# A change to a kernel

A Trainium2 kernel in raw Bass. Each change is traced through the code before it is run; then its result is given, and at the end why.

## The inputs

From the reference program:

~~~python
D_MODEL = 1024
BATCH = 1
SEQ = 1024
DEPTH = 2
N_MIXERS = 2
PLE_DIM = 256
CONV_DIM = D_MODEL
CONV_WIDTH = 31
HEAD_DIM = 64
HEADS_PER_GROUP = 8
DILATION_GROUPS = ((128, 1), (512, 4), (2048, 16))
N_GROUPS = len(DILATION_GROUPS)
QKV_DIM = N_GROUPS * HEADS_PER_GROUP * HEAD_DIM
ATTN_OUT_DIM = HEADS_PER_GROUP * HEAD_DIM
BLOCK = 128
ROPE_THETA = 500000.0
ROT_DIM = HEAD_DIM // 4
EPS = 1e-6
NEG_INF = -1e30
N_CONV_LAYERS = (DEPTH + 1) // 2
N_ATTN_LAYERS = DEPTH // 2
OUT_SCALE = (2.0 * DEPTH) ** -0.5
PLE_SCALE = 0.5
DEPTH_2 = 1
GRID_W = 64
NA_HEADS = 8
NA_HEAD_DIM = 64
NA_WIDTH = NA_HEADS * NA_HEAD_DIM
NA_ROWS = 8
NA_COLS = 16
RET_HEADS = 4
RET_QK_DIM = 64
RET_V_DIM = 2 * RET_QK_DIM
RET_QK_WIDTH = RET_HEADS * RET_QK_DIM
RET_V_WIDTH = RET_HEADS * RET_V_DIM
RET_CHUNK = 128
ROPE_BASE = 10000.0
MIX_WIDTH = NA_WIDTH + RET_V_WIDTH
IN_WIDTH = 3 * NA_WIDTH + 2 * RET_QK_WIDTH + 2 * RET_V_WIDTH
D_FF = 4 * D_MODEL
NEG = -1e30
F32 = jnp.float32
def setup_inputs(seed=0):
    out = dict(first_inputs(seed))
    for name, value in second_inputs(seed + 1).items():
        if name != "x":
            out[name + "_2"] = value
    return out
def setup_inputs(seed=0):
    import zlib
    import numpy as np
    out = dict(_drawn_inputs(seed))
    spreads = {}
    factors = {'norm_g': 8.0,
     'conv_dw_b': 6.37,
     'conv_ln_g': 8.0,
     'conv_ln_b': 8.0,
     'attn_q_norm': 8.0,
     'attn_k_norm': 8.0,
     'ple_norm_g': 64.0,
     'na_rpb_2': 200.0,
     'ret_norm_gain_2': 51.17,
     'norm_mix_2': 10.303,
     'norm_mlp_2': 51.744,
     'norm_final_2': 19.182}
    for name, (base, spread) in spreads.items():
        noise = np.random.default_rng([zlib.crc32(name.encode()), seed]).standard_normal(out[name].shape)
        drawn = base * np.exp(spread * noise) if base else spread * noise
        out[name] = __import__('jax').numpy.asarray(drawn.astype(out[name].dtype))
    for name, factor in factors.items():
        out[name] = (out[name] * factor).astype(out[name].dtype)
    return out
~~~

## The kernel

This version passes the check below. Parts that the changes do not touch are left out, as marked.

~~~python
from collections import defaultdict
from contextlib import ExitStack, contextmanager
import concourse.bass as bass
from concourse import mybir
F32 = mybir.dt.float32
F32R = mybir.dt.float32r
I32 = mybir.dt.int32
ALU = mybir.AluOpType
ACT = mybir.ActivationFunctionType
AX = mybir.AxisListType
P = 128
D = 1024
T = 1024
KT = D // P
HALF = 512
# ... lines 16 to 18 left out
HD = 64
ROT_HALF = HD // 8
PAIRS = 4
GROUPS = 3
BLOCKS = T // P
GRID_W = 64
NA_ROWS = 8
RET_HEADS = 4
# ... lines 27 to 29 left out
SCALE = HD**-0.5
# ... lines 31 to 37 left out
POOL_TAPS = 11
# ... lines 39 to 52 left out
NA_KEYS = [(0, 4, False), (0, 4, False), (0, 5, True), (1, 5, True), (2, 5, True), (3, 5, True),
# ... lines 54 to 58 left out
class Tally:
# ... lines 60 to 63 left out
        self.ab = 0
    def now(self, name, back=0):
        at = self.base[name] - back
        for i, per in self.loops:
            at = i * per.get(name, 0) + at
        return at
    def next(self, name, n=1):
        self.base[name] += n
        return self.now(name)
    @contextmanager
    def loop(self, eng, count, **per):
        start = dict(self.base)
        with eng.Fori(0, count) as i:
            self.loops.append((i, per))
            yield i
            self.loops.pop()
        found = {k: v - start.get(k, 0) for k, v in self.base.items() if v != start.get(k, 0)}
        assert found == per, f"one pass raises {found}"
        for k, v in per.items():
            self.base[k] = start.get(k, 0) + count * v
class Region:
    def __init__(self, nc, *spans):
        self.nc, self.spans = nc, [list(s) for s in spans]
    def take(self, name, shape, dt=F32):
        n = 4
        for x in shape[1:]:
            n *= x
        for span in self.spans:
            if span[1] - span[0] >= n:
                at = span[0]
                span[0] += -(-n // 32) * 32
                self.at = at
                return self.nc.alloc_sbuf_tensor_at(name, shape, dt, offset=at)
        raise ValueError(f"no room for {name}")
def build(nc, x, p, positions, vecs, dw, w, wp, rpb, decay, masks, na_masks, rot, mats, diffs, stats_dram, out,
          stop=99):
    with ExitStack() as ctx:
# ... lines 101 to 105 left out
        S = Semaphores()
        N_USE = {0: 32, 1: 40, 2: 80, 3: 92, 4: 116, 5: 124}.get(stop, N_W)
        base = -(-nc.sbuf_base // 64) * 64
        end = nc.sbuf_usable_end
        KB = 1024
        X0, HA0, HB0, W0, M0 = base, base + 32 * KB, base + 96 * KB, base + 160 * KB, base + 184 * KB
# ... lines 112 to 117 left out
        HB = split_pair("HB", HB0, KT)
# ... lines 119 to 130 left out
        free0 = rm.spans[0][0]
# ... lines 132 to 168 left out
        st = ra.take("st", [P, GROUPS, BLOCKS, 2, 2])
        st_x = ra.take("st_x", [P, GROUPS, GROUPS, BLOCKS, 2, 2])
        cw = ra.take("cw", [P, 3, GROUPS * GROUPS * BLOCKS * 2])
        q_root = ra.take("q_root", [P, T])
        at_q = Region(nc, (ra.at, ra.at + 4 * KB))
        sc = [at_q.take(f"sc{i}", [P, 2, 2 * P]) for i in range(2)]
        k_root = ra.take("k_root", [P, T])
        at_k = Region(nc, (ra.at, ra.at + 4 * KB))
        pt = [at_k.take(f"pt{i}", [P, 4 * P]) for i in range(2)]
        YS = split_pair("YS", HB0 + 32 * KB, PAIRS)
        rmix = Region(nc, (HA0, HB0), (free0, end))
        mix = rmix.take("mix", [P, KT, T])
        nqT, nkT, nvT = (rmix.take(n, [P, T]) for n in ("nqT", "nkT", "nvT"))
        nV = rmix.take("nV", [P, BLOCKS, P])
        na_mask = rmix.take("na_mask", [P, NA_ALL + NA_INNER, GRID_W])
        bias = [rmix.take(f"bias{h}", [P, NA_ALL + NA_INNER, GRID_W]) for h in range(2)]
        nO = rmix.take("nO", [P, BLOCKS, 2, HD])
        NK = 5 * P
        nsc = [rmix.take(f"nsc{i}", [P, NK]) for i in range(2)]
        npt = [rmix.take(f"npt{i}", [P, NK]) for i in range(2)]
        nst = rmix.take("nst", [P, 2, 2, BLOCKS])
        rr = Region(nc, (HA0 + 32 * KB, HB0), (free0, end))
        rqT, rkT, rtmp, rcos, rsin = (rr.take(n, [P, T]) for n in ("rqT", "rkT", "rtmp", "rcos", "rsin"))
        rV = rr.take("rV", [P, BLOCKS, P])
        SPAN = T + (BLOCKS - 1) * P
        decay_t = rr.take("decay_t", [P, SPAN])
        sd = rr.take("sd", [P, 2, T])
        d_neg = Region(nc, (rr.at, rr.at + 8 * KB)).take("d_neg", [P, SPAN])
        lg = rr.take("lg", [P, 2, RET_HEADS])
        r_root, r_m1 = (rr.take(n, [P, T]) for n in ("r_root", "r_m1"))
        def lg_col(way, head):
            return lg[:, way, bass.ds(head, 1)]
        p_a, p_b = side("A", HA0), side("B", HB0)
        AB = [ctx.enter_context(nc.psum_tensor(f"ps_{n}", [P, T], F32)) for n in "AB"]
        CD = [ctx.enter_context(nc.psum_tensor(f"ps_{n}", [P, T], F32)) for n in "CD"]
        OC = T - HD
        block = ctx.enter_context(nc.Block())
        UNITS = [(h, b) for h in range(2) for b in range(BLOCKS)]
# ... lines 207 to 227 left out
        def _(sp):
            n = Tally()
            def weight_pair(t):
                for q in range(2):
                    sp.wait_ge(S[f"w_ready{q}"], n.now(f"w_ready{q}"))
                    n.next(f"w_ready{q}")
                    sp.dma_start(w_raw[q][:, :, :], w[t + q]).then_inc(S[f"w_loaded{q}"], 16)
            for q in range(2):
                sp.sem_inc(S[f"w_ready{q}"], 1)
# ... lines 237 to 247 left out
            if stop == 2:
# ... lines 249 to 251 left out
                sp.wait_ge(S["stored"], 16 * PAIRS)
                return
            if stop == 4:
                sp.wait_ge(S["r_out"], RET_HEADS)
# ... lines 256 to 271 left out
        def _(pool):
# ... lines 273 to 275 left out
            def split_lo(q):
                pool.wait_ge(S["w_rounded"], n.next("w_rounded"))
                pool.tensor_tensor(w_lo[q][:, :, :], w_raw[q][:, :, :], w_hi[q][:, :, :].bitcast(F32),
                                   ALU.subtract).then_inc(S[f"w_ready{q}"], 1)
            def split_weights(q):
                pool.wait_ge(S[f"w_loaded{q}"], n.next(f"w_loaded{q}", 16))
                pool.wait_ge(S[f"lin_done{q}"], n.next(f"lin_done{q}"))
# ... lines 283 to 287 left out
            def add_taps(u, part, first=False):
                for j in range(ADD_ENDS[part], ADD_ENDS[part + 1]):
                    if j == 0:
                        pool.wait_ge(S["tap_product"], n.next("tap_product"))
                        if not first:
                            pool.wait_ge(S["y_ready"], n.now("y_ready"))
                            n.next("y_ready")
                    pool.wait_ge(S["tap_product"], n.next("tap_product"))
                    if j > 0:
                        pool.wait_ge(S["pool_tap"], n.now("pool_tap"))
                    pool.tensor_tensor(accp[u][:, :], (tap_out[0] if j == 0 else accp[u])[:, :],
                                       tap_out[(j + 1) % 2][:, :], ALU.add).then_inc(S["pool_tap"], 1)
# ... lines 300 to 322 left out
            with n.loop(pool, (N_USE - W_TILES["conv_in"]) // 2 - 1, w_loaded0=16, w_loaded1=16, lin_done0=1,
                        lin_done1=1, w_rounded=2):
# ... lines 325 to 331 left out
        def _(pe):
            n = Tally()
            def take_ab():
                b = n.ab
                n.ab ^= 1
                pe.wait_ge(S[f"ab_free{b}"], n.now(f"ab_free{b}"))
                n.next(f"ab_free{b}")
                return b
            def take_cd():
                b = n.cd
                n.cd ^= 1
                pe.wait_ge(S[f"cd_free{b}"], n.now(f"cd_free{b}"))
                n.next(f"cd_free{b}")
                return b
            def products(b, q, h, ks, w0=0, first=True, last=True):
                hi, lo = h
                for k in ks:
                    for step, (wt, act) in enumerate(((w_hi[q], hi), (w_hi[q], lo), (w_lo[q], hi))):
                        for c in range(2):
                            cols = slice(c * HALF, (c + 1) * HALF)
                            op = pe.matmul(AB[b][:, cols], wt[:, w0 + k, :], act[:, k, cols],
                                           start=(first and k == ks[0] and step == 0),
                                           stop=(last and k == ks[-1] and step == 2))
                return op
            def linear(q, h, pre=None):
                pe.wait_ge(S[f"w_ready{q}"], n.next(f"w_ready{q}"))
                b = take_ab()
                for k in range(KT):
                    if pre:
                        pre(k)
                    op = products(b, q, h, [k], first=(k == 0), last=(k == KT - 1))
                op.then_inc(S[f"lin_done{q}"], 1)
                return b
# ... lines 365 to 369 left out
            def norm_stats():
                pe.wait_ge(S["ssum_added"], n.next("ssum_added", KT))
                column_sums(ssum, ones, take_cd()).then_inc(S["stats_done"], 1)
            def opening(q, h):
                split = n.base["h_ready"]
                linear(q, h, pre=lambda k: pe.wait_ge(S["h_ready"], split + k + 1))
                n.next("h_ready", KT)
                norm_stats()
            for b in range(2):
                pe.sem_inc(S[f"ab_free{b}"], 1)
# ... lines 380 to 403 left out
            def gated_side(h, p_sb):
                def side_tile(t):
                    pe.wait_ge(S[f"wp_loaded{t}"], n.next(f"wp_loaded{t}", 16))
                    b = take_ab()
                    for k in range(PLE_K):
                        for c in range(2):
                            cols = slice(c * HALF, (c + 1) * HALF)
                            op = pe.matmul(AB[b][:, cols], wp_sb[t][:, k, :], p_sb[k][:, cols],
                                           start=(k == 0), stop=(k == PLE_K - 1))
                    op.then_inc(S["side_done"], 1)
                opening(0, h)
# ... lines 415 to 417 left out
                linear(1, h)
                side_tile(1)
                with n.loop(pe, KT // 2 - 1, w_ready0=1, w_ready1=1, ab_free0=2, ab_free1=2, wp_loaded0=16,
                            wp_loaded1=16):
                    for t in range(2):
                        linear(t, h)
                        side_tile(t)
            if stop < 1:
                return
# ... lines 427 to 469 stand in the diff
                tile = take_ab()
                other = tile ^ 1
                for u in range(BLOCKS + 2):
                    if u < BLOCKS:
                        op = products(tile, q, HA, [u], first=(u == 0), last=(u == KT - 1))
                        if u == KT - 1:
                            op.then_inc(S[f"lin_done{q}"], 1)
                        if u == 0:
                            pe.wait_ge(S["qk_ready"], n.next("qk_ready"))
                            pe.wait_ge(S[f"ab_free{other}"], n.now(f"ab_free{other}"))
                        else:
                            pe.wait_ge(S["scores_out"], n.next("scores_out"))
                        k0, nk, _ = attn_keys(g, u)
                        for h in range(2):
                            rows, at = slice(HD * h, HD * h + HD), h * HALF
                            op = pe.matmul(AB[other][:, at:at + nk * P], qT[rows, u * P:(u + 1) * P],
                                           kT[rows, k0 * P:(k0 + nk) * P], start=True, stop=True)
                        op.then_inc(S["scores_done"], 1)
                    if u == 1:
                        turn(lambda c: vT[:, c * P:(c + 1) * P], BLOCKS)[1].then_inc(S["v_turned"], 1)
                    if 1 <= u <= BLOCKS:
                        pe.wait_ge(S["probs_ready"], n.next("probs_ready"))
                        nk, s = attn_keys(g, u - 1)[1], sc[(u - 1) % 2]
                        slots[u - 1], op = turn(lambda c: s[:, c // nk, c % nk * P:(c % nk + 1) * P], 2 * nk)
                        op.then_inc(S["turned"], 1)
                    if u >= 2:
                        k0, nk, _ = attn_keys(g, u - 2)
                        pe.wait_ge(S["turned_copied"], n.next("turned_copied"))
# ... lines 498 to 503 left out
                        op.then_inc(S["unit_done"], 1)
# ... lines 505 to 508 left out
            def linear_around(q, at, middle):
                pe.wait_ge(S[f"w_ready{q}"], n.next(f"w_ready{q}"))
# ... lines 511 to 513 left out
                products(b, q, HA, range(at, KT), first=False).then_inc(S[f"lin_done{q}"], 1)
# ... lines 515 to 544 left out
            with n.loop(pe, PAIRS - 1, w_ready0=5, w_ready1=5, ab_free0=5, ab_free1=5, cd_free0=17, cd_free1=17,
                        q_sq=3, k_sq=3, qk_ready=3, probs_ready=24, turned_copied=24,
                        scores_out=24, O_scaled=1):
# ... lines 548 to 553 left out
            def out_half(t, half, pre=None):
                if half == 0:
                    pe.wait_ge(S[f"w_ready{t}"], n.next(f"w_ready{t}"))
                b = take_ab()
                for k in range(PAIRS):
                    if pre:
                        pre(k)
                    op = products(b, t, YS, [k], w0=half * PAIRS, first=(k == 0), last=(k == PAIRS - 1))
                op.then_inc(S["half_done"] if half == 0 else S[f"lin_done{t}"], 1)
            out_half(0, 0, ys_ready)
            out_half(0, 1)
            out_half(1, 0)
            out_half(1, 1)
            for t in range(2):
                out_half(t, 0)
                out_half(t, 1)
# ... lines 570 to 598 stand in the diff
                bv = linear(0, HB)
                linear(1, HB)
                evacuated(bv)
                turned, op = turn(lambda c: rtmp[:, c * P:(c + 1) * P], BLOCKS)
                op.then_inc(S["v_turned"], 1)
                v_copied = n.now(f"cd_free{turned}")
                pe.wait_ge(S["rqk_ready"], n.next("rqk_ready"))
                for h in range(2):
                    rows = slice(HD * h, HD * h + HD)
                    slots = []
                    for jt in range(BLOCKS + 1):
                        if jt < BLOCKS:
                            b = take_ab()
                            slots.append(b)
                            for c in range(2):
                                cols = slice(c * HALF, (c + 1) * HALF)
                                op = pe.matmul(AB[b][:, cols], rkT[rows, jt * P:(jt + 1) * P], rqT[rows, cols],
                                               start=True, stop=True)
                            op.then_inc(S["rs_done"], 1)
                        if jt == 1:
                            pe.wait_ge(S[f"cd_free{turned}"], v_copied)
                            out_b = take_cd()
                        if jt >= 1:
                            evacuated(slots[jt - 1])
                            for c in range(2):
                                cols = slice(c * HALF, (c + 1) * HALF)
# ... lines 625 to 631 stand in the diff
                    if h == 0:
                        linear(1, HB)
                        evacuated(bv)
                        turned, op = turn(lambda c: rtmp[:, c * P:(c + 1) * P], BLOCKS)
                        op.then_inc(S["v_turned"], 1)
                        v_copied = n.now(f"cd_free{turned}")
                    pe.wait_ge(S["r_sq_ready"], n.next("r_sq_ready"))
                    column_sums(r_root, ones, take_cd()).then_inc(S["r_var"], 1)
# ... lines 640 to 643 left out
            linear(0, HB, pre=mix_ready)
            linear(1, HB)
            with n.loop(pe, KT // 2 - 1, w_ready0=1, w_ready1=1, ab_free0=1, ab_free1=1):
                for t in range(2):
                    linear(t, HB)
# ... lines 649 to 666 left out
        def _(act):
# ... lines 668 to 671 left out
            def after(name):
                act.wait_ge(S[name], n.next(name))
            def pass_ab(count=1):
                for _ in range(count):
                    n.next(f"ab_free{n.ab}")
                    n.ab ^= 1
            def after_ab():
                b = n.ab
                n.ab ^= 1
                act.wait_ge(S[f"ab_free{b}"], n.next(f"ab_free{b}"))
# ... lines 682 to 686 left out
            def inverse_root(dst, b, scale, done):
                act.activation(dst, CD[b][:, :], ACT.Ln, scale=scale, bias=eps[:, :]).then_inc(S[f"cd_free{b}"], 1)
                act.wait_ge(S[f"cd_free{b}"], n.now(f"cd_free{b}"))
                act.activation(dst, dst, ACT.Exp, scale=-0.5).then_inc(S[done], 1)
            def norm_stats():
                after("stats_done")
                b, _ = next_cd()
                inverse_root(rstd[:, :], b, 1.0 / D, "rstd_ready")
            def absorb(gain, hi, xs):
                settle()
                act.activation(hi, xs, ACT.Identity, scale=gain).then_inc(S["hi_ready"], 1)
                act.wait_ge(S["ssum_added"], n.now("ssum_added"))
# ... lines 699 to 701 left out
            def round_weights(q, first=False):
                act.wait_ge(S[f"w_loaded{q}"], n.next(f"w_loaded{q}", 16))
                if not first:
                    act.wait_ge(S[f"lin_done{q}"], n.next(f"lin_done{q}"))
# ... lines 706 to 718 left out
            def tap_products(u, c, part):
                if part == 0:
                    act.wait_ge(S["glu_ready"], n.next("glu_ready"))
                    act.wait_ge(S["tap_product"], n.now("tap_product"))
# ... lines 723 to 726 left out
                for j in range(TAP_ENDS[part], TAP_ENDS[part + 1]):
                    at = CONV_W - POOL_TAPS + j
                    if j != 1:
                        sums = 0 if j == 0 else max(j - 2, 1)
                        act.wait_ge(S["pool_tap"], n.now("pool_tap") + sums)
# ... lines 732 to 740 left out
            def gate(c):
                after_ab()
                settle()
                act.activation(G[:, c, :], G[:, c, :], ACT.Silu).then_inc(S["gate_silu"], 1)
# ... lines 745 to 758 left out
            with n.loop(act, KT // 2 - 1, ab_free0=3, ab_free1=3, w_loaded0=48, w_loaded1=48, lin_done0=3,
                        lin_done1=3, glu_ready=2, act_dw_ready=2, pool_tap=2 * (POOL_TAPS - 1),
# ... lines 761 to 772 left out
            act.activation(ssum[:, :], CD[b][:, :], ACT.Identity, scale=1.0 / D).then_inc(free, 1)
# ... lines 774 to 779 left out
            b, _ = next_cd()
# ... lines 781 to 795 left out
            def gated_side(layer, name, h, p_sb):
# ... lines 797 to 801 left out
                def side_pass(i, last):
                    for t in range(2):
# ... lines 804 to 806 left out
                        pass_ab()
                        after("x_new")
                        absorb(dcol(name, m), h[0][:, m, :], X[:, m, :])
                        if not last:
                            act.dma_start(wp_sb[t][:, :, :], wp[layer, m + 2]).then_inc(S[f"wp_loaded{t}"], 16)
                with n.loop(act, KT // 2 - 1, ab_free0=2, ab_free1=2, x_new=2, ssum_added=2) as i:
# ... lines 813 to 818 left out
                return
            norm_stats()
            act.dma_start(pos_i[:, :], bass.AP(tensor=positions.tensor, offset=0, ap=[[0, P], [1, T]])) \
                .then_inc(S["pos_loaded"], 16)
            act.dma_start(mask[:, :], masks).then_inc(S["mask_loaded"], 16)
            def attention(keys, s, t, v, stats):
# ... lines 825 to 831 stand in the diff
                probabilities(1)
                after("v_turned")
                b, free = next_cd()
                act.copy(v[:, :, :].rearrange("p b d -> p (b d)"), CD[b][:, :]).then_inc(free, 1)
                for u in range(len(UNITS)):
                    nk = keys(UNITS[u][1])[1]
                    after("turned")
                    b, _ = next_cd()
                    if u >= 2:
                        after("unit_done")
                    act.copy(t[u % 2][:, 0:nk * P], CD[b][:, 0:nk * P]).then_inc(S["turned_copied"], 1)
                    if u + 2 < len(UNITS):
                        probabilities(u + 2)
                after("unit_done")
                after("unit_done")
            def dilated(g):
                def probabilities(u):
                    nk = attn_keys(g, u)[1]
# ... lines 850 to 854 left out
                    op.then_inc(S["probs_ready"], 1)
# ... lines 856 to 859 left out
                act.copy(V[:, :, :].rearrange("p b d -> p (b d)"), CD[b][:, :]).then_inc(free, 1)
                for u in range(BLOCKS):
                    nk = attn_keys(g, u)[1]
                    after("turned")
                    b, _ = next_cd()
                    if u >= 2:
                        after("unit_done")
                    act.copy(pt[u % 2][:, 0:2 * nk * P], CD[b][:, 0:2 * nk * P]).then_inc(S["turned_copied"], 1)
# ... lines 868 to 875 left out
            def roots(between=None):
                for name, src, root, dst in (("q", q_in, q_root, qT), ("k", k_in, k_root, kT)):
# ... lines 878 to 887 left out
                    b, _ = next_cd()
# ... lines 889 to 892 left out
            def pair(j, last):
                def load_stats(g):
                    act.wait_ge(S["stats_stored"], n.now("stats_stored"))
# ... lines 896 to 899 left out
                for g in range(GROUPS):
# ... lines 901 to 904 left out
                    act.wait_ge(S["probs_ready"], n.next("probs_ready", BLOCKS))
# ... lines 906 to 911 left out
                act.activation(y_at[:, j, :], y_at[:, j, :], ACT.Silu).then_inc(S["gate_silu"], 1)
# ... lines 913 to 918 left out
            with n.loop(act, PAIRS - 1, ab_free0=5, ab_free1=5, cd_free0=17, cd_free1=17, q_sum=3, k_sum=3,
                        q_gained=3, k_gained=3, scores_out=24,
                        v_turned=3, turned=24, unit_done=24, probs_ready=24, stats_stored=80, stats_seen=240,
# ... lines 922 to 927 left out
            act.wait_ge(S[f"cd_free{b}"], n.now(f"cd_free{b}"))
            for k in range(PAIRS):
                act.copy(YS[0][:, k, :], y_at[:, k, :]).then_inc(S["ys_hi"], 1)
            absorb_sum("ple1", HA)
            gated_side(1, "mix", HB, p_b)
            if stop < 4:
                return
            norm_stats()
            act.dma_start(na_mask[:, :, :], na_masks).then_inc(S["na_mask_loaded"], 16)
            def load_bias(pair):
                for h in range(2):
                    for d0, count, at in ((1, NA_ALL, 0), (3, NA_INNER, NA_ALL)):
                        for par in (1, 0):
                            row = (pair * 2 + h) * RPB_HEAD + ((d0 - par) * RPB_ROW + RPB_COLS // 2)
                            src = bass.AP(tensor=rpb.tensor, offset=row,
                                          ap=[[RPB_COLS - 1, GRID_W], [RPB_ROW, count], [1, GRID_W]])
# ... lines 944 to 950 stand in the diff
                    if t == 0:
                        load_bias(pair)
                    pass_ab(3)
                    attention(lambda bq: NA_KEYS[bq][:2], nsc, npt, nV,
                              lambda h, bq, w: nst[:, h, w, bq:bq + 1])
                    if t == 0:
# ... lines 957 to 960 left out
                    act.copy(mix[:, pair, :], CD[b][:, :]).then_inc(free, 1)
            act.wait_ge(free, n.now(f"cd_free{b}"))
            act.dma_start(rcos[:, :], rot[0]).then_inc(S["rcos_loaded"], 16)
            act.dma_start(rsin[:, :], rot[1]).then_inc(S["rsin_loaded"], 16)
            act.dma_start(lg[:, :, :], decay).then_inc(S["decay_loaded"], 16)
            act.wait_ge(S["decay_loaded"], 16)
            act.activation(lg[:, :, :], lg[:, :, :], ACT.Exp).then_inc(S["gamma_ready"], 1)
# ... lines 968 to 975 stand in the diff
                    pass_ab()
                    after_ab()
                    g = mix[:, i * 2 + h + PAIRS, :]
                    settle()
                    act.activation(g, g, ACT.Silu).then_inc(S["gate_silu"], 1)
                def decay_table():
                    after("decay_arg")
                    act.activation(decay_t[:, :], decay_t[:, :], ACT.Exp).then_inc(S["decay_ready"], 1)
                def values_turned():
                    after("v_turned")
                    b, free = next_cd()
                    act.copy(rV[:, :, :].rearrange("p b d -> p (b d)"), CD[b][:, :]).then_inc(free, 1)
                def head_out():
                    pass_ab(BLOCKS)
                    act.wait_ge(S["sd_used"], n.next("sd_used", BLOCKS))
                    b, free = next_cd()
                    act.activation(r_m1[:, :], CD[b][:, :], ACT.Identity, scale=SCALE).then_inc(free, 1)
                def squares():
                    b, free = next_cd()
                    act.wait_ge(free, n.now(f"cd_free{b}"))
                    act.activation(r_root[:, :], r_m1[:, :], ACT.Square).then_inc(S["r_sq_ready"], 1)
                def head_root():
# ... lines 998 to 1004 stand in the diff
                gate(0)
                decay_table()
                values_turned()
                head_out()
                load_diffs()
                decay_table()
# ... lines 1011 to 1019 left out
            for k in range(KT):
                if k >= PAIRS:
                    act.wait_ge(S["r_out"], k - PAIRS + 1)
                act.copy(HB[0][:, k, :], mix[:, k, :]).then_inc(S["mix_hi"], 1)
# ... lines 1024 to 1027 left out
            def up():
                for t in range(KT):
                    after_ab()
                    act.wait_ge(S["u_ready"], n.now("u_ready"))
# ... lines 1032 to 1034 left out
                    act.copy(HB[0][:, t, :], sq[:, :]).then_inc(S["u_hi"], 1)
# ... lines 1036 to 1039 left out
            act.wait_ge(S["u_ready"], n.now("u_ready"))
# ... lines 1041 to 1051 left out
        def _(dve):
            n = Tally()
            def after(name, count=1):
                dve.wait_ge(S[name], n.next(name, count))
            def next_ab():
                b = n.ab
                n.ab ^= 1
                n.next(f"ab_free{b}")
                return b, S[f"ab_free{b}"]
# ... lines 1061 to 1068 left out
            def step(op):
                op.then_inc(S["dve_step"], 1)
                dve.wait_ge(S["dve_step"], n.next("dve_step"))
            def absorb(gain, h, k, xs):
                after("hi_ready")
                dve.scalar_tensor_tensor(h[1][:, k, :], xs, gain, h[0][:, k, :].bitcast(F32), ALU.mult,
                                         ALU.subtract).then_inc(S["h_ready"], 1)
                after("sq_ready")
                dve.wait_ge(S["ssum_added"], n.now("ssum_added"))
                dve.tensor_tensor(ssum[:, :], ssum[:, :], sq[:, :], ALU.add).then_inc(S["ssum_added"], 1)
# ... lines 1079 to 1089 left out
            dve.wait_ge(S["h_ready"], KT)
# ... lines 1091 to 1095 left out
            def evacuate(dst, q, ps=None):
                after(f"lin_done{q}")
                b, free = next_ab()
                dve.tensor_tensor(dst, AB[b][:, :] if ps is None else ps(AB[b]),
                                  rstd[:, :] if ps is None else ps(rstd), ALU.mult).then_inc(free, 1)
                return b
            TAPS = CONV_W - POOL_TAPS
            ENDS = (0, TAPS // 3, 2 * TAPS // 3, TAPS)
            def taps(u, c, part):
                for j in range(ENDS[part], ENDS[part + 1]):
                    tap, win = dw_col(c, j), ypad[u][:, j:j + T]
                    acc = (Y[:, c, :], acc1[:, :])[j % 2]
                    dve.wait_ge(S["dve_tap"], n.now("dve_tap", 1))
# ... lines 1109 to 1116 left out
                if part == 2:
                    dve.wait_ge(S["dve_tap"], n.now("dve_tap"))
                    dve.tensor_tensor(Y[:, c, :], Y[:, c, :], acc1[:, :], ALU.add).then_inc(S["dve_tap"], 1)
                    dve.wait_ge(S["dve_tap"], n.next("dve_tap"))
            def add_others(u, c):
                after("pool_tap", POOL_TAPS - 1)
                dve.tensor_tensor(Y[:, c, :], Y[:, c, :], accp[u][:, :], ALU.add).then_inc(S["y_ready"], 1)
                dve.wait_ge(S["y_ready"], n.next("y_ready"))
            def gated_values(u, q, between=lambda: None):
                b = evacuate(ypad[u][:, PAD:], q)
                dve.wait_ge(S[f"ab_free{b}"], n.now(f"ab_free{b}"))
# ... lines 1128 to 1163 left out
            dve.wait_ge(free, n.now(f"cd_free{b}"))
# ... lines 1165 to 1168 left out
            dve.wait_ge(S["gate_silu"], n.next("gate_silu", KT))
# ... lines 1170 to 1178 left out
            def absorb_sum(name, h, halves=False):
                clear_sum()
                per = dict(half_done=1, lin_done0=1) if halves else dict(lin_done0=1, lin_done1=1)
                def one(m, done):
                    after(done)
                    b, free = next_ab()
                    dve.tensor_tensor(X[:, m, :], X[:, m, :], AB[b][:, :], ALU.add).then_inc(free, 1)
                    dve.wait_ge(free, n.now(f"ab_free{b}"))
# ... lines 1187 to 1196 left out
            def gated_side(name, h):
# ... lines 1198 to 1200 left out
                with n.loop(dve, KT // 2, ab_free0=2, ab_free1=2, hi_ready=2, sq_ready=2, ssum_added=2, lin_done0=1,
                            lin_done1=1, side_gate=2, side_done=2, x_new=2) as i:
                    for t in range(2):
                        m = i * 2 + t
                        evacuate(ta[:, :], t)
                        after("side_gate")
                        after("side_done")
                        b, free = next_ab()
                        dve.tensor_tensor(ta[:, :], AB[b][:, :], ta[:, :], ALU.mult).then_inc(free, 1)
                        dve.wait_ge(free, n.now(f"ab_free{b}"))
                        dve.tensor_tensor(X[:, m, :], X[:, m, :], ta[:, :], ALU.add).then_inc(S["x_new"], 1)
                        dve.wait_ge(S["x_new"], n.next("x_new"))
                        absorb(dcol(name, m), h, m, X[:, m, :])
            if stop < 1:
                return
            gated_side("norm1", HA)
            if stop < 2:
                return
# ... lines 1219 to 1234 stand in the diff
                for u in range(len(UNITS)):
                    if u + 2 < len(UNITS):
                        softmax_input(u + 2)
                    after("unit_done")
                    b, free = next_cd()
                    dve.tensor_copy(out_of(*UNITS[u]), CD[b][:, OC:T]).then_inc(free, 1)
                after("turned", 2)
            def dilated(g):
                other = n.ab ^ 1
                def softmax_input(u):
                    _, nk, m = attn_keys(g, u)
                    after("scores_done")
# ... lines 1247 to 1249 left out
                    for h in range(2):
                        op = dve.tensor_tensor_reduce(sc[u % 2][:, h, 0:nk * P],
                                                      AB[other][:, h * HALF:h * HALF + nk * P],
                                                      mask[:, m:m + nk * P], -SCALE, 3e38, ALU.add, ALU.min,
                                                      st[:, g, u, h, 0:1])
                    op.then_inc(S["scores_out"], 1)
# ... lines 1256 to 1258 left out
                for u in range(BLOCKS):
# ... lines 1260 to 1263 left out
                    dve.tensor_copy(O[:, g, u, :], CD[b][:, T - P:T]).then_inc(free, 1)
                after("turned", 2)
            def rope(name, src, root, dst, g):
                after(name + "_swapped", 4 * 16)
                dve.tensor_tensor(src[:, :], src[:, :], cosT[:, :], ALU.mult).then_inc(S["dve_step"], 1)
# ... lines 1269 to 1302 left out
            def pair(j, last):
# ... lines 1304 to 1338 left out
                dve.tensor_tensor(y_at[:, j, :], CD[b][:, :], y_at[:, j, :], ALU.mult).then_inc(free, 1)
                dve.wait_ge(free, n.now(f"cd_free{b}"))
            for dst in (qT, kT):
                step(dve.memset(dst[:, :], 0.0))
            qkv(0, 0, first=True)
            with n.loop(dve, PAIRS - 1, ab_free0=5, ab_free1=5, cd_free0=17, cd_free1=17, lin_done0=5, lin_done1=5,
                        q_swapped=192, k_swapped=192, q_root_ready=3, k_root_ready=3, dve_step=34, scores_done=24,
                        turned=24, unit_done=24, stats_seen=240, share_ready=1, gate_silu=1, combined=1) as j:
                pair(j, last=False)
            pair(PAIRS - 1, last=True)
# ... lines 1349 to 1351 left out
            for k in range(PAIRS):
                dve.wait_ge(S["ys_hi"], k + 1)
                dve.tensor_tensor(YS[1][:, k, :], y_at[:, k, :], YS[0][:, k, :].bitcast(F32),
                                  ALU.subtract).then_inc(S["ys_ready"], 1)
            absorb_sum("ple1", HA, halves=True)
            gated_side("mix", HB)
            if stop < 4:
                return
# ... lines 1360 to 1377 stand in the diff
                        return bias[h][:, r0:r0 + 2 * nk, :].rearrange("p r c -> p (r c)")
                    attention(lambda bq: NA_KEYS[bq][:2], nsc, bias_of, lambda h, bq: nO[:, bq, h, :],
                              lambda h, bq, w: nst[:, h, w, bq:bq + 1])
                    for b in range(2):
                        dve.wait_ge(S[f"cd_free{b}"], n.now(f"cd_free{b}"))
                    step(dve.reciprocal(nst[:, :, 1, :], nst[:, :, 1, :]))
                    scale = nst[:, :, 1, :].rearrange("p h b -> p b h").unsqueeze(3)
# ... lines 1385 to 1399 stand in the diff
                    step(dve.tensor_tensor(t[:, :], t[:, :], rcos[:, :], ALU.mult))
                    b, free = next_cd()
                    dve.tensor_tensor(r_m1[:, :], CD[b][:, :], rsin[:, :], ALU.mult).then_inc(free, 1)
                    dve.wait_ge(free, n.now(f"cd_free{b}"))
                    op = dve.tensor_tensor(t[:, :], t[:, :], r_m1[:, :], ALU.add)
                    if t is rqT:
                        step(op)
                op.then_inc(S["rqk_ready"], 1)
                def decay_args(h):
                    head = i * 2 + h
                    after("diffs_loaded", 16)
                    step(dve.tensor_scalar(d_neg[:, :], decay_t[:, :], 0.0, lg_col(1, head), ALU.min, ALU.mult))
                    step(dve.tensor_scalar(decay_t[:, :], decay_t[:, :], 0.0, lg_col(0, head), ALU.max, ALU.mult))
                    dve.tensor_tensor(decay_t[:, :], decay_t[:, :], d_neg[:, :], ALU.subtract) \
                        .then_inc(S["decay_arg"], 1)
                def less_mean():
                    after("r_sum")
                    b, free = next_cd()
                    dve.scalar_tensor_tensor(r_m1[:, :], CD[b][:, :], -1.0 / P, r_m1[:, :], ALU.mult,
                                             ALU.add).then_inc(free, 1)
                def finish(h):
# ... lines 1421 to 1424 left out
                    dve.scalar_tensor_tensor(gate, r_m1[:, :], dcol("ret_gain", i * 2 + h), gate, ALU.mult,
                                             ALU.mult).then_inc(S["r_out"], 1)
                    dve.wait_ge(S["r_out"], n.next("r_out"))
# ... lines 1428 to 1476 left out
            def down(t):
                after(f"lin_done{t % 2}")
                b, free = next_ab()
                dve.tensor_tensor(X[:, t, :], X[:, t, :], AB[b][:, :], ALU.add).then_inc(free, 1)
# ... lines 1481 to 1486 left out
            for t in range(KT + 1):
                if t < KT:
                    down(t)
                if t >= 1:
                    after("sq_ready")
                    dve.wait_ge(S["ssum_added"], n.now("ssum_added"))
                    dve.tensor_tensor(ssum[:, :], ssum[:, :], (sq, ta)[(t - 1) % 2][:, :],
                                      ALU.add).then_inc(S["ssum_added"], 1)
# ... lines 1495 to 1500 left out
def _tables():
# ... lines 1502 to 1509 left out
    first = np.clip(c - 8, 0, GRID_W - 16)
    k = np.arange(GRID_W)
    seen = (k[None, :] >= first[:, None]) & (k[None, :] < first[:, None] + 16)
    rows = np.arange(-4, 6)
# ... lines 1514 to 1599 left out
~~~

## The check

Each version is built for the chip and then run in the instruction-level simulator with its race detector on. The run must end, and the outputs must be finite and agree with the reference within bounds. A version can fail by a data race, a semaphore race, a deadlock, NaN or inf, wrong values, a read of memory that it has not written, or a refusal by the build. The simulator fills memory that was never written with NaN and refuses most reads of bytes that still belong to an earlier tile.

## Change 1, to the kernel above

~~~diff
--- before.py
+++ after.py
@@ -427,43 +427,50 @@
             gated_side(HB, p_a)
             if stop < 2:
                 return
-            def scores(u, keys, q, k):
-                h, bq = UNITS[u]
-                k0, nk = keys(bq)
-                b = take_ab()
-                rows = slice(HD * h, HD * h + HD)
-                for c in range(0, nk, 4):
-                    cn = min(4, nk - c)
-                    op = pe.matmul(AB[b][:, c * P:(c + cn) * P], q[rows, bq * P:(bq + 1) * P],
-                                   k[rows, (k0 + c) * P:(k0 + c + cn) * P], start=True, stop=True)
-                op.then_inc(S["scores_done"], 1)
             def turn(src, count):
                 b = take_cd()
                 for c in range(count):
                     op = pe.transpose(CD[b][:, c * P:(c + 1) * P], src(c), ident[:, :])
                 return b, op
-            def values(u, b, keys, t, v):
-                h, bq = UNITS[u]
-                k0, nk = keys(bq)
-                pe.wait_ge(S["turned_copied"], n.next("turned_copied"))
-                for c in range(nk):
-                    op = pe.matmul(CD[b][:, OC:T], t[u % 2][:, c * P:(c + 1) * P],
-                                   v[:, k0 + c, HD * h:HD * h + HD], start=(c == 0), stop=(c == nk - 1))
-                op.then_inc(S["unit_done"], 1)
-            def attention(keys, q, k, v_t, s, t, v):
+            def neighbourhood(q):
                 slots = {}
+                pe.wait_ge(S[f"w_ready{q}"], n.next(f"w_ready{q}"))
+                tile = take_ab()
+                other = tile ^ 1
                 for u in range(len(UNITS) + 2):
                     if u < len(UNITS):
-                        scores(u, keys, q, k)
+                        if u % 2 == 0:
+                            op = products(tile, q, HB, [u // 2], first=(u == 0), last=(u == 2 * KT - 2))
+                            if u == 2 * KT - 2:
+                                op.then_inc(S[f"lin_done{q}"], 1)
+                        if u == 0:
+                            pe.wait_ge(S[f"ab_free{other}"], n.now(f"ab_free{other}"))
+                        else:
+                            pe.wait_ge(S["scores_out"], n.next("scores_out"))
+                        h, bq = UNITS[u]
+                        k0, nk, _ = NA_KEYS[bq]
+                        rows = slice(HD * h, HD * h + HD)
+                        for c in range(0, nk, 4):
+                            cn = min(4, nk - c)
+                            op = pe.matmul(AB[other][:, c * P:(c + cn) * P], nqT[rows, bq * P:(bq + 1) * P],
+                                           nkT[rows, (k0 + c) * P:(k0 + c + cn) * P], start=True, stop=True)
+                        op.then_inc(S["scores_done"], 1)
                     if u == 1:
-                        turn(lambda c: v_t[:, c * P:(c + 1) * P], BLOCKS)[1].then_inc(S["v_turned"], 1)
+                        turn(lambda c: nvT[:, c * P:(c + 1) * P], BLOCKS)[1].then_inc(S["v_turned"], 1)
                     if 1 <= u <= len(UNITS):
                         pe.wait_ge(S["probs_ready"], n.next("probs_ready"))
-                        _, nk = keys(UNITS[u - 1][1])
-                        slots[u - 1], op = turn(lambda c: s[(u - 1) % 2][:, c * P:(c + 1) * P], nk)
+                        nk = NA_KEYS[UNITS[u - 1][1]][1]
+                        slots[u - 1], op = turn(lambda c: nsc[(u - 1) % 2][:, c * P:(c + 1) * P], nk)
                         op.then_inc(S["turned"], 1)
                     if u >= 2:
-                        values(u - 2, slots[u - 2], keys, t, v)
+                        h, bq = UNITS[u - 2]
+                        k0, nk, _ = NA_KEYS[bq]
+                        pe.wait_ge(S["turned_copied"], n.next("turned_copied"))
+                        for c in range(nk):
+                            op = pe.matmul(CD[slots[u - 2]][:, OC:T], npt[u % 2][:, c * P:(c + 1) * P],
+                                           nV[:, k0 + c, HD * h:HD * h + HD], start=(c == 0), stop=(c == nk - 1))
+                        op.then_inc(S["unit_done"], 1)
+                n.next("scores_out")
             def dilated(g, q):
                 slots = {}
                 pe.wait_ge(S[f"w_ready{q}"], n.next(f"w_ready{q}"))
@@ -570,29 +577,25 @@
             gated_side(HA, p_b)
             if stop < 4:
                 return
-            norm_stats()
-            pe.wait_ge(S["h_ready"], n.next("h_ready", KT))
-            with n.loop(pe, PAIRS // 2, w_ready0=3, w_ready1=3, ab_free0=19, ab_free1=19, cd_free0=18, cd_free1=18,
-                        probs_ready=32, turned_copied=32, nO_scaled=2):
+            opening(0, HB)
+            with n.loop(pe, PAIRS // 2, w_ready0=3, w_ready1=3, ab_free0=3, ab_free1=3, cd_free0=18, cd_free1=18,
+                        scores_out=32, probs_ready=32, turned_copied=32, nO_scaled=2):
                 def turn_out():
                     pe.wait_ge(S["nO_scaled"], n.next("nO_scaled"))
                     turn(lambda c: nO[:, c, :, :].rearrange("p h d -> p (h d)"), BLOCKS)[1] \
                         .then_inc(S["combined"], 1)
                 for t in range(2):
-                    linear(t, HB)
                     linear(t ^ 1, HB)
                     if t == 1:
                         turn_out()
                     linear(t, HB)
-                    attention(lambda bq: NA_KEYS[bq][:2], nqT, nkT, nvT, nsc, npt, nV)
+                    neighbourhood(t ^ 1)
                 turn_out()
-            with n.loop(pe, RET_HEADS // 2, w_ready0=3, w_ready1=3, ab_free0=11, ab_free1=11, cd_free0=5, cd_free1=5,
-                        rqk_ready=1, r_sq_ready=2):
+            for i in range(RET_HEADS // 2):
                 def evacuated(b):
                     pe.wait_ge(S[f"ab_free{b}"], n.now(f"ab_free{b}"))
-                bq = linear(0, HB)
                 bk = linear(1, HB)
-                evacuated(bq)
+                evacuated(bk ^ 1)
                 column_sums(rqT, perm, take_cd()).then_inc(S["rq_swapped"], 1)
                 evacuated(bk)
                 column_sums(rkT, perm, take_cd()).then_inc(S["rk_swapped"], 1)
@@ -625,7 +628,7 @@
                                 op = pe.matmul(CD[out_b][:, cols], rV[:, jt - 1, :], sd[:, (jt - 1) % 2, cols],
                                                start=(jt == 1), stop=(jt == BLOCKS))
                             op.then_inc(S["sd_used"], 1)
-                    if h == 0:
+                    if h == 0 or i == 0:
                         bv = linear(0, HB)
                     pe.wait_ge(S[f"cd_free{out_b}"], n.now(f"cd_free{out_b}"))
                     column_sums(r_m1, ones, take_cd()).then_inc(S["r_sum"], 1)
@@ -825,7 +828,7 @@
                 def probabilities(u):
                     h, bq = UNITS[u]
                     nk = keys(bq)[1]
-                    after_ab()
+                    after("scores_out")
                     act.activation(s[u % 2][:, 0:nk * P], s[u % 2][:, 0:nk * P], ACT.Exp, scale=-1.0,
                                    bias=stats(h, bq, 0), accum_out=stats(h, bq, 1)).then_inc(S["probs_ready"], 1)
                 probabilities(0)
@@ -944,7 +947,8 @@
                             act.dma_start(bias[h][par * GRID_W:(par + 1) * GRID_W, at:at + count, :], src) \
                                 .then_inc(S["bias_loaded"], 16)
             n.next("combined", PAIRS)
-            with n.loop(act, PAIRS // 2, ab_free0=19, ab_free1=19, cd_free0=18, cd_free1=18, v_turned=2,
+            pass_ab()
+            with n.loop(act, PAIRS // 2, ab_free0=3, ab_free1=3, cd_free0=18, cd_free1=18, scores_out=32, v_turned=2,
                         turned=32, unit_done=32, combined=2) as i:
                 for t in range(2):
                     pair = i * 2 + t
@@ -968,8 +972,7 @@
             act.wait_ge(S["gamma_ready"], 1)
             act.activation(lg[:, :, :], lg[:, :, :], ACT.Ln, scale=-1.0, bias=1.0).then_inc(S["gamma_ready"], 1)
             act.wait_ge(S["gamma_ready"], 2)
-            with n.loop(act, RET_HEADS // 2, ab_free0=11, ab_free1=11, cd_free0=5, cd_free1=5, v_turned=2,
-                        decay_arg=2, r_var=2, sd_used=16) as i:
+            for i in range(RET_HEADS // 2):
                 def load_diffs():
                     act.dma_start(decay_t[:, :], diffs).then_inc(S["diffs_loaded"], 16)
                 def gate(h):
@@ -998,7 +1001,7 @@
                     after("r_var")
                     b, _ = next_cd()
                     inverse_root(r_root[:, :], b, 1.0 / P, "r_root_ready")
-                pass_ab(2)
+                pass_ab(1 if i == 0 else 2)
                 next_cd()
                 next_cd()
                 load_diffs()
@@ -1219,16 +1222,16 @@
             next_cd()
             after("rstd_ready")
             def attention(keys, s, bias_of, out_of, stats):
+                other = n.ab ^ 1
                 def softmax_input(u):
                     h, bq = UNITS[u]
                     nk = keys(bq)[1]
                     after("scores_done")
                     if u >= 2:
                         after("turned")
-                    b, free = next_ab()
                     settle()
-                    dve.tensor_tensor_reduce(s[u % 2][:, 0:nk * P], AB[b][:, 0:nk * P], bias_of(h, bq), -SCALE,
-                                             3e38, ALU.add, ALU.min, stats(h, bq, 0)).then_inc(free, 1)
+                    dve.tensor_tensor_reduce(s[u % 2][:, 0:nk * P], AB[other][:, 0:nk * P], bias_of(h, bq), -SCALE,
+                                             3e38, ALU.add, ALU.min, stats(h, bq, 0)).then_inc(S["scores_out"], 1)
                 softmax_input(0)
                 softmax_input(1)
                 next_cd()
@@ -1360,18 +1363,16 @@
             next_cd()
             after("rstd_ready")
             dve.wait_ge(S["na_mask_loaded"], 16)
-            with n.loop(dve, PAIRS // 2, ab_free0=19, ab_free1=19, cd_free0=18, cd_free1=18, lin_done0=3, lin_done1=3,
+            evacuate(nqT[:, :], 0)
+            with n.loop(dve, PAIRS // 2, ab_free0=3, ab_free1=3, cd_free0=18, cd_free1=18, lin_done0=3, lin_done1=3,
                         bias_loaded=256, dve_step=6, scores_done=32, turned=32, unit_done=32):
-                q = 0
-                for _ in range(2):
-                    evacuate(nqT[:, :], q)
-                    evacuate(nkT[:, :], q ^ 1)
+                for t in range(2):
+                    evacuate(nkT[:, :], t ^ 1)
                     after("bias_loaded", 128)
                     for h in range(2):
                         step(dve.scalar_tensor_tensor(bias[h][:, :, :], bias[h][:, :, :], 1.0 / SCALE,
                                                       na_mask[:, :, :], ALU.mult, ALU.add))
-                    evacuate(nvT[:, :], q)
-                    q ^= 1
+                    evacuate(nvT[:, :], t)
                     def bias_of(h, bq):
                         k0, nk, inner = NA_KEYS[bq]
                         r0 = NA_ALL if inner else 2 * (k0 - bq) + 6
@@ -1385,15 +1386,15 @@
                     dve.tensor_tensor(nO[:, :, :, :], nO[:, :, :, :], scale.to_broadcast([P, BLOCKS, 2, HD]),
                                       ALU.mult).then_inc(S["nO_scaled"], 1)
                     next_cd()
+                    evacuate(nqT[:, :], t ^ 1)
             for b in range(2):
                 dve.wait_ge(S[f"cd_free{b}"], n.now(f"cd_free{b}"))
             for name in ("rcos_loaded", "rsin_loaded"):
                 dve.wait_ge(S[name], 16)
             dve.wait_ge(S["gamma_ready"], 2)
-            with n.loop(dve, RET_HEADS // 2, ab_free0=11, ab_free1=11, cd_free0=5, cd_free1=5, lin_done0=3,
-                        lin_done1=3, rq_swapped=1, rk_swapped=1, dve_step=9, diffs_loaded=32, decay_ready=2,
-                        rs_done=16, sd_used=16, r_sum=2, r_root_ready=2, gate_silu=2, r_out=2) as i:
-                evacuate(rqT[:, :], 0)
+            for i in range(RET_HEADS // 2):
+                if i:
+                    evacuate(rqT[:, :], 0)
                 evacuate(rkT[:, :], 1)
                 for name, t in (("rq_swapped", rqT), ("rk_swapped", rkT)):
                     after(name)
~~~

### Trace

1. Hunks in order.
- PE attention: `scores`, `values` and `attention` go. `neighbourhood(q)` interleaves one weight tile into `AB[tile]` with scores in `AB[other]`. It touches `w_ready`, `lin_done`, `scores_out`, `scores_done` and `turned`.
- PE driver: `opening(0, HB)` replaces the stats and the `h_ready` wait. Each trip does k, v, `neighbourhood(t ^ 1)`. The retention loop is unrolled and has no q linear at its head.
- PE retention: `linear(0, HB)` also at `h == 1, i == 0`.
- ACT: `after("scores_out")` replaces `after_ab()`; one `pass_ab()` stands before the loop; counts change; retention is unrolled with `pass_ab(1 if i == 0 else 2)`.
- DVE: scores are read from `AB[other]` and raise `scores_out`; q is evacuated before the loop and at each trip's end, into `nqT`; `if i:` guards `rqT`.

2. Weight order. The old slots were 0,1,0 / 1,0,1 per two pairs. The new order is opening 0; t=0: k 1, v 0, next q 1; t=1: k 0, v 1, next q 0; then it repeats. After two passes that is 1+12=13 tiles, the last in slot 0, which is the first retention q. Retention i=0 then takes 1,0,1 (k, v, gate), 0,1 after h=0, and 0 after h=1. i=1 takes 1,0,1,0,1, and the closing `linear(0, HB, pre=mix_ready)` takes 0. Alternation never breaks and the total is unchanged, so slots and tile numbers keep their old pairing.

3. Are the matmul flags right in `neighbourhood`? u=0,2,...,14 gives k=0..7. `first=(u == 0)` starts each half only at k=0, step 0. u=14 is `2 * KT - 2`, so `last` and `lin_done` fall there. `AB[tile]` and `AB[other]` are 4 KiB each, two banks apiece, so a score's `start=True` cannot clear the tile's written bits: the Trainium skill's PSUM page confines the clear to one bank.

4. Bank parity. Let q be in p; k takes p^1, v takes p, `take_ab` gives tile p^1, other is p. DVE has evacuated q, k, v when `other = n.ab ^ 1` runs, so its `n.ab` is p^1 and other is p. They agree. Per pass each engine makes six steps: 3 per bank, matching `ab_free0=3, ab_free1=3`, and parity returns at the back edge. ACT's `pass_ab()` plus `pass_ab(3)` twice gives the same.

5. Do the first scores wait for their inputs? `pe.wait_ge(S[f"ab_free{other}"], n.now(...))` demands the evacuation of v. On DVE that follows the k evacuation and two `step` waits; the q evacuation came earlier. So nqT, nkT and nvT (turned at u=1) are all written. The preceding `products` at u=0 touches only tile, whose bank was freed by k's evacuation through `take_ab`.

6. Reuse of `AB[other]`. u=1 waits for scores_out of unit 0, u=15 for that of unit 14: 15 waits, then `n.next("scores_out")` skips one without waiting. Does the next k linear overwrite unit 15's scores? It takes bank other, and its `ab_free` wait was already met by v. But at u=16 PE waited for `probs_ready` of unit 15, which ACT raises after `after("scores_out")` for unit 15, raised by DVE's read. That chain closes it, and 16 per trip gives `scores_out=32` on PE and ACT. The earlier base is consistent on both, since the pair loop's assert fixes 24 per pass; the lines with the dilated tail are left out.

7. Circular waits. DVE runs inputs 0 and 1, then per u input u+2, then unit_done(u). Input u+2 needs scores u+2, which needs scores_out(u+1), already raised by DVE. Its `after("turned")` needs turned(u), raised at PE step u+1, before scores u+2. ACT raises probs(u+2) after copying turned(u). Nothing needs an item behind itself. At trip end DVE scales nO, then evacuates q; PE meanwhile does k in other, perhaps `turn_out`, then v in tile, which waits for that evacuation. At t=1 `turn_out` waits for `nO_scaled`, raised before the evacuation. No cycle.

8. Overwriting nqT. DVE has consumed all 16 `scores_done` and 16 `unit_done` before `evacuate(nqT[:, :], t ^ 1)`, so no score matmul still reads it. `lin_done` counts: t=0 uses 1,0,1, t=1 uses 0,1,0, three each, as declared. `dve_step` is three per trip, six in all. CD: 1+16+1 per trip, 18 per bank per pass.

9. The last evacuation goes to `nqT`, yet retention reads `rqT`. Who writes rqT for i=0? `rmix` begins at HA0; mix is 8*1024*4 = 32 KiB, so nqT sits at HA0+32 KiB. `rr` starts at `HA0 + 32 * KB` and its first take is rqT. Shape [P, T] and dtype F32 are the same, so the bytes are identical. rkT coincides with nkT, rtmp with nvT; rcos and rsin begin 12 KiB further on, so ACT's DMAs spare the q. The two names are allocated with explicit offsets, and the bytes were written by DVE, so the read finds finished data.

10. Ordering of that read. PE's i=0 does `bk = linear(1, HB)`, then `evacuated(bk ^ 1)`. The previous take was the neighbourhood tile, so bk is the opposite bank and bk^1 is the tile. Its `n.now` includes the nqT evacuation. `column_sums(rqT, perm, ...)` is ordered. DVE's in-place rotation follows `rq_swapped`.

11. The early q for i=1. PE issues it after h=1's eight score tiles and before r_sum. Consumers count eight scores, then q: DVE at i=1 `evacuate(rqT[:, :], 0)`, ACT `pass_ab(2)`. Same sequence as before, only earlier on PE. At i=1, bk^1 is again q's bank. Does DVE overwrite rqT during scoring? `lin_done0` completes after every h=1 score matmul, as matmuls complete in program order according to the Trainium skill's TensorE page. r_sum does not hang on the q evacuation: it uses CD, and k's `take_ab` waits only for a score's evacuation.

12. Unrolling. With integer i, `bass.ds(head, 1)`, `mix[:, i * 2 + h + PAIRS, :]` and `dcol` take plain numbers; the body of `dcol` is left out. The old assert showed that each tallied name advances by its per-pass count, so direct `n.next` calls give the same values. `bv` reassigned at h=1 is not used afterwards.

13. `opening(0, HB)`. It waits `h_ready` at split+k+1, advances by KT, then does norm_stats. ACT's norm_stats needs `stats_done`, and DVE reaches `rstd_ready` before evacuating; the absorbs raising h_ready do not need this linear. nqT's bytes, formerly HA's low half, were last read by PE in the earlier gated side, whose `lin_done` DVE consumed.

14. Weighing. Each constant agrees with its body. The riskiest new access is the first retention read of rqT through bytes written as nqT; `rqT` first in `rr` at `HA0 + 32 * KB` together with `evacuated(bk ^ 1)` closes it. Next comes the reuse of `AB[other]`, closed by the `probs_ready` wait. The forecast is a pass, with residual doubt on left-out lines.

Verdict before the run: it passes the check (chance of passing: 90 in 100).

### Result

The version read memory that it had not written, or went out of bounds.

~~~text
RuntimeError: Attempt to read data for sbuf tensor rqT_123 (id: 80) accessed memory that's potentially conflicting with
  - nqT_110 (line 96, 
~~~

## Trying a fix

The message, cut after "line 96,", says that a read through rqT_123 met bytes that still belong to nqT_110; 96 stands on the nqT line. Step 9 is right about the addresses: mix takes 32 KiB, so nqT starts at HA0 + 32 KiB, where rr places rqT. Its conclusion is wrong, because the two are separate tensors. The change's `evacuate(nqT[:, :], t ^ 1)` writes the first retention q, `if i:` skips the write to rqT, and `column_sums(rqT, perm, ...)` then reads it. The repair must give writer and reader one tensor. The write sits in a two-pass loop and also serves later pairs, so the allocation is the right place: rqT becomes nqT, and rr starts 4 KiB later. rkT and rtmp get evacuations of their own before use.

~~~diff
--- before.py
+++ after.py
@@ -188,6 +188,7 @@
         npt = [rmix.take(f"npt{i}", [P, NK]) for i in range(2)]
         nst = rmix.take("nst", [P, 2, 2, BLOCKS])
-        rr = Region(nc, (HA0 + 32 * KB, HB0), (free0, end))
-        rqT, rkT, rtmp, rcos, rsin = (rr.take(n, [P, T]) for n in ("rqT", "rkT", "rtmp", "rcos", "rsin"))
+        rqT = nqT
+        rr = Region(nc, (HA0 + 36 * KB, HB0), (free0, end))
+        rkT, rtmp, rcos, rsin = (rr.take(n, [P, T]) for n in ("rkT", "rtmp", "rcos", "rsin"))
         rV = rr.take("rV", [P, BLOCKS, P])
         SPAN = T + (BLOCKS - 1) * P
~~~

The last neighbourhood evacuation, the swap matmul, the rotation and the i=1 evacuation now name one tensor, so no read crosses owners. T floats are exactly 4 KiB, so every later rr address stays put and no space is added. `evacuated(bk ^ 1)` still orders the first read. The remaining risk is the unrolled retention, which the first fault hid: the early q, its bank parity and integer indices in left-out helpers. The counts recount correctly, so a pass is likely. Chance of passing: 88 in 100.

The patched version passed the check.

The run confirms that one tensor for both uses passes the check; the patched version was not run on a chip. Address, data and order are as before, so the patch only quiets the check and gives up no overlap. "rkT and rtmp get evacuations of their own" is printed for rkT alone; for rtmp it rests on a left-out line. Reading `nqT` at i = 0, in the swap and in the first multiply of the rotation, which would then write `rqT`, would be another place for the repair; it was not run.

## Why change 1 failed

The check refuses most reads of bytes that still belong to an earlier tile, as its own text states; ownership passes by a write, not by a shared offset. Before the change `evacuate(rqT[:, :], 0)` ran on every retention trip ahead of the first read. By the code the chip would read the intended bytes, written by the vector engine and ordered by `evacuated(bk ^ 1)`; only the checker objects.

The trace in hindsight. Step 9 went wrong. It asked the right question, "Who writes rqT for i=0?", and closed with "the bytes were written by DVE, so the read finds finished data". It assumed that equal bytes suffice, without testing the stated rule on ownership. The two `take` calls each reach `alloc_sbuf_tensor_at(name, ...)`, so the printed code shows two tensors. Step 10 closed the ordering, which was sound but did not answer ownership. Step 14 named this as the riskiest access and repeated the same closing.

The counts of steps 2, 4 and 6 (13 weight tiles, three takes per bank per pass, 16 scores_out per trip and 32 per pass of two trips) stand on recount.

To carry over. When a change drops the first write to a tensor and relies on another tensor placed at the same offset, check whether the read goes through the same tensor as the write of those bytes, whatever names the code gives it; equal address and shape do not satisfy this simulator.
